# A change to a kernel

A Trainium2 kernel in Tile. Each change is traced through the code before it is run; then its result is given, and at the end why.

## The inputs

From the reference program:

~~~python
D_MODEL = 1024
BATCH = 1
SEQ = 512
DEPTH = 2
N_MIXERS = 2
N_POOL_LAYERS = (DEPTH + 1) // 2
N_ATTN_LAYERS = DEPTH // 2
POOL_WINDOWS = (2, 4, 8, 16)
N_POOL_GROUPS = len(POOL_WINDOWS)
POOL_GC = D_MODEL // N_POOL_GROUPS
HEAD_DIM = 64
N_HEADS = D_MODEL // HEAD_DIM
N_KV_HEADS = 4
N_GROUPS = N_HEADS // N_KV_HEADS
WINDOW = 128
BLOCK = 128
QKV_DIM = (N_HEADS + 2 * N_KV_HEADS) * HEAD_DIM
D_FF = 2816
CONV_W = 3
RMS_EPS = 1e-6
kernel_name = "hybrid_pool_swa_sink_alibi_convffn"
_drawn_inputs = setup_inputs
def setup_inputs(seed: int = 0) -> dict:
    key = jax.random.key(seed)
    ks = jax.random.split(key, 16)
    f32 = jnp.float32
    nrm = lambda k, shape, s: jax.random.normal(k, shape, f32) * s
    return {
        "x": nrm(ks[0], (BATCH, SEQ, D_MODEL), 1.0),
        "pool_w": nrm(ks[1], (N_POOL_LAYERS, N_POOL_GROUPS, POOL_GC, POOL_GC), POOL_GC ** -0.5),
        "pool_b": nrm(ks[2], (N_POOL_LAYERS, N_POOL_GROUPS, POOL_GC), 0.02),
        "pool_scale": 1.0 + nrm(ks[3], (N_POOL_LAYERS, D_MODEL), 0.05),
        "attn_w_qkv": nrm(ks[4], (N_ATTN_LAYERS, D_MODEL, QKV_DIM), D_MODEL ** -0.5),
        "attn_b_qkv": nrm(ks[5], (N_ATTN_LAYERS, QKV_DIM), 0.02),
        "attn_sinks": nrm(ks[6], (N_ATTN_LAYERS, N_HEADS), 0.5),
        "attn_w_o": nrm(ks[7], (N_ATTN_LAYERS, N_HEADS * HEAD_DIM, D_MODEL), (N_HEADS * HEAD_DIM) ** -0.5),
        "norm_mix": 1.0 + nrm(ks[8], (DEPTH, D_MODEL), 0.05),
        "norm_ffn": 1.0 + nrm(ks[9], (DEPTH, D_MODEL), 0.05),
        "ffn_w_in": nrm(ks[10], (DEPTH, D_MODEL, 2 * D_FF), D_MODEL ** -0.5),
        "ffn_conv_w": nrm(ks[11], (DEPTH, CONV_W, 2 * D_FF), CONV_W ** -0.5),
        "ffn_conv_b": nrm(ks[12], (DEPTH, 2 * D_FF), 0.02),
        "ffn_w_out": nrm(ks[13], (DEPTH, D_FF, D_MODEL), D_FF ** -0.5),
        "norm_f": 1.0 + nrm(ks[14], (D_MODEL,), 0.05),
    }
def setup_inputs(seed=0):
    import zlib
    import numpy as np
    out = dict(_drawn_inputs(seed))
    spreads = {}
    factors = {'pool_b': 2.841, 'attn_b_qkv': 4.116, 'attn_sinks': 3.635, 'ffn_conv_b': 3.384}
    for name, (base, spread) in spreads.items():
        noise = np.random.default_rng([zlib.crc32(name.encode()), seed]).standard_normal(out[name].shape)
        drawn = base * np.exp(spread * noise) if base else spread * noise
        out[name] = jnp.asarray(drawn.astype(out[name].dtype))
    for name, factor in factors.items():
        out[name] = (out[name] * factor).astype(out[name].dtype)
    return out
~~~

## The kernel

This version passes the check below. Lines that stand in the diff are not repeated here, as marked.

~~~python
from contextlib import ExitStack
import concourse.bass as bass
import concourse.tile as tile
from concourse import mybir
from concourse._compat import with_exitstack
from concourse.masks import make_identity
F32 = mybir.dt.float32
F32R = mybir.dt.float32r
I32 = mybir.dt.int32
AF = mybir.ActivationFunctionType
ALU = mybir.AluOpType
AX = mybir.AxisListType
P = 128
D = 1024
S = 512
NC = D // P
NT = S // P
WINDOWS = (2, 4, 8, 16)
BW = P + 16
FF = 2816
NF = FF // P
NFH = NF // 2
HD = 64
NH = 16
NKV = 4
EPS = 1e-6
MASKED = -1.0e32
V_PB = 0
V_PS = V_PB + NC
V_NM = V_PS + NC
V_NFF = V_NM + 2 * NC
V_NFIN = V_NFF + 2 * NC
V_BQKV = V_NFIN + NC
V_CW = V_BQKV + 12
V_CB = V_CW + 2 * 3 * 2 * NF
V_BV = V_CB + 2 * 2 * NF
# ... lines 37 to 52 stand in the diff
        T.matmul(ps, lhsT=wh, rhs=xl, start=False, stop=False, **kw)
        T.matmul(ps, lhsT=wl, rhs=xh, start=False, stop=stop, **kw)
    def weights(src, n, name):
        raw = wp.tile([P, 1024], F32, tag="raw", name=f"{name}_raw", bufs=3)
        nc.sync.dma_start(raw[:, :n], src)
        h = wp.tile([P, 1024], F32R, tag="wh", name=f"{name}_h")
        l = wp.tile([P, 1024], F32R, tag="wl", name=f"{name}_l")
        A.activation(h[:, :n], raw[:, :n], AF.Copy)
        V.tensor_tensor(l[:, :n], raw[:, :n], h[:, :n].bitcast(F32), ALU.subtract)
# ... lines 62 to 77 stand in the diff
    def col(i):
# ... lines 79 to 188 stand in the diff
        cw = [col(V_CW + (layer * 3 + t) * 2 * NF + m) for t in range(3)]
        t = fp.tile([P, S], F32, tag="t", name=f"{name}_t", bufs=4)
        A.activation(t, u, AF.Identity, bias=col(V_CB + layer * 2 * NF + m), scale=cw[2])
# ... lines 192 to 306 stand in the diff
            V.scalar_tensor_tensor(vv, ps, r[:, j : j + 1], vec[:, V_BV : V_BV + 256], ALU.mult, ALU.add)
            dh, dl = (t[:, j, : 8 * HD].rearrange("p (n z d) -> p n z d", n=4, z=2)[:, :, 1, :] for t in (vh, vl))
            v4 = vv.rearrange("p (n d) -> p n d", n=4)
            A.activation(dh, v4, AF.Copy)
# ... lines 311 to 391 stand in the diff
                mm3(ps, vw, px, i == 0, i == len(steps) - 1)
            p2 = ps.rearrange("p (a q) -> p a q", a=2)
# ... lines 394 to 426 stand in the diff
    from concourse.bass_utils import run_bass_kernel_spmd
    a = {k: np.asarray(v) for k, v in inputs.items()}
    def cols(v):
        v = v.reshape(-1, v.shape[-1] // P, P)
        return v.transpose(2, 0, 1).reshape(P, -1)
    b_qkv = a["attn_b_qkv"][0]
    vecs = np.concatenate(
        [
            cols(a["pool_b"].reshape(1, D)),
            cols(a["pool_scale"]),
            cols(a["norm_mix"]),
            cols(a["norm_ffn"]),
            cols(a["norm_f"].reshape(1, D)),
            cols(b_qkv.reshape(1, -1)),
            cols(a["ffn_conv_w"].reshape(6, 2 * FF)),
            cols(a["ffn_conv_b"]),
            np.broadcast_to(b_qkv[None, -256:], (P, 256)),
            np.broadcast_to(a["attn_sinks"], (P, NH)),
        ],
        axis=1,
    )
    def tiles(w, k, m):
        n = w.shape[1] // m
        return w.reshape(k, P, n, m).transpose(2, 1, 0, 3).reshape(n, P, k * m)
    x = a["x"][0]
    w_qkv = a["attn_w_qkv"][0]
    kq = tiles(w_qkv[:, :1280], NC, P)
    w_in = np.stack([tiles(w, NC, P).reshape(2, NF, P, D).transpose(1, 0, 2, 3) for w in a["ffn_w_in"]])
    w_out = np.stack([np.stack([tiles(w[i * FF // 2 : (i + 1) * FF // 2], NFH, P) for i in range(2)]) for w in a["ffn_w_out"]])
    arrays = {
        "x_tok": x,
        "x_t": x.reshape(S, NC, P).transpose(2, 1, 0),
        "vecs": vecs,
        "w_pool": a["pool_w"][0].reshape(4, 2, P, 256).transpose(2, 0, 1, 3).reshape(P, 2048),
        "w_kq": np.concatenate([kq[8:], kq[:8]]),
        "w_v": tiles(w_qkv[:, 1280:], NC, 256)[0],
        "w_o": tiles(a["attn_w_o"][0], NC, P),
        "w_in": w_in,
        "w_out": w_out,
    }
# ... lines 467 to 474 stand in the diff
~~~

## The check

Each version is built for the chip and then run in the instruction-level simulator with its race detector on. The run must end, and the outputs must be finite and agree with the reference within bounds. A version can fail by a data race, a semaphore race, a deadlock, NaN or inf, wrong values, a read of memory that it has not written, or a refusal by the build. The simulator fills memory that was never written with NaN and refuses most reads of bytes that still belong to an earlier tile. Tile gives a tile its slot at its first write; tiles of one tag take their slots in the order in which the code first writes them, while other ready work may be reordered; a deadlock over slots is found when the kernel is built. The race detector takes semaphore waits and drains, with what follows from them, as order. Queue order serves between TensorE's matmuls and transposes, except in the row-tile case below; on another engine it does not order a compute instruction's write after an earlier compute instruction's read, whatever the distance. It also counts as data races, when nothing orders them, two engines on one PSUM bank and 32-partition quadrant, reads included; two matmuls from different row tiles of one tiling mode into one bank and quadrant; and two Pool instructions in which different Q7 cores both read or both write the same 16 partitions, the cores being counted from each operand's start partition. A wait on an engine's compute instruction covers its earlier compute instructions. Most reads of SBUF or PSUM bytes last written under another tensor's name are refused, padding included.

## Change 1, to the kernel above

~~~diff
--- before.py
+++ after.py
@@ -37,16 +37,16 @@
 V_SINK = V_BV + 256
 NV = V_SINK + NH
 @with_exitstack
-def trunk(ctx: ExitStack, tc: tile.TileContext, x_tok, x_t, vecs, w_pool, w_kq, w_v, w_o, w_in, w_out, out):
+def trunk(ctx: ExitStack, tc: tile.TileContext, x_tok, x_t, vecs, w_pool, w_kq, w_v, w_o, w_in, w_out, out_a, out_b):
     nc = tc.nc
     V, A, G, T = nc.vector, nc.scalar, nc.gpsimd, nc.tensor
+    PSUM = bass.MemoryType.PSUM
     cst = ctx.enter_context(tc.tile_pool(name="cst", bufs=1))
     wp = ctx.enter_context(tc.tile_pool(name="wp", bufs=4))
     xp = ctx.enter_context(tc.tile_pool(name="xp", bufs=NC))
     sm = ctx.enter_context(tc.tile_pool(name="sm", bufs=2))
-    pp = ctx.enter_context(tc.tile_pool(name="pp", bufs=8, space=bass.MemoryType.PSUM))
-    def psum(name):
-        return pp.tile([P, S], F32, tag="ps", name=name)
+    def bank(pool, tag, n, name):
+        return pool.tile([P, S], F32, tag=tag, name=name, bufs=n)
     def mm3(ps, w, x, start, stop, **kw):
         (wh, wl), (xh, xl) = w, x
         T.matmul(ps, lhsT=wh, rhs=xh, start=start, stop=False, **kw)
@@ -62,16 +62,33 @@
         return h, l
     def part(w, k, m=P):
         return tuple(t[:, k * m : (k + 1) * m] for t in w)
+    def in_weights(layer, j, s):
+        return weights(w_in[layer, j, s], D, f"wi{layer}_{j}_{s}")
+    def out_weights(layer, half, m):
+        w = [
+            weights(w_out[layer, half, m, :, a * P : b * P], (b - a) * P, f"wo{layer}_{half}_{m}_{a}")
+            for a, b in ((0, 6), (6, NFH))
+        ]
+        return [part(w[k // 6], k % 6) for k in range(NFH)]
     first = tc.tile_pool(name="first", bufs=1)
     fst = first.__enter__()
     xt = fst.tile([P, NT, D], F32, name="xt")
     for i in range(NT):
         nc.sync.dma_start(xt[:, i, :], x_tok[i * P : (i + 1) * P, :])
     vec = cst.tile([P, NV], F32, name="vec")
-    nc.sync.dma_start(vec, vecs)
     wpool = []
-    for g in range(4):
-        wpool.append(weights(w_pool[:, g * 512 : (g + 1) * 512], 512, f"wpool{g}"))
+    for g in range(0, 4, 2):
+        raw = fst.tile([P, 1024], F32, name=f"wpool{g}_raw")
+        nc.sync.dma_start(raw, w_pool[:, g * 512 : (g + 2) * 512])
+        if g == 0:
+            nc.sync.dma_start(vec, vecs)
+        for i in range(2):
+            sl = slice(i * 512, (i + 1) * 512)
+            hh = fst.tile([P, 512], F32R, name=f"wpool{g + i}_h")
+            ll = fst.tile([P, 512], F32R, name=f"wpool{g + i}_l")
+            A.activation(hh, raw[:, sl], AF.Copy)
+            V.tensor_tensor(ll, raw[:, sl], hh.bitcast(F32), ALU.subtract)
+            wpool.append((hh, ll))
     h = [xp.tile([P, S], F32, tag="h", name=f"h{c}") for c in range(NC)]
     for c in range(NC):
         nc.sync.dma_start(h[c], x_t[:, c, :])
@@ -79,110 +96,111 @@
         return vec[:, i : i + 1]
     ident = cst.tile([P, P], F32, name="ident")
     make_identity(nc, ident)
+    rc = cst.tile([P, 16], F32, name="rc")
+    for t in range(15):
+        G.memset(rc[:, t : t + 1], 1.0 / (t + 1))
+    band = fst.tile([P, 8, BW], F32, name="band")
+    for g, w in enumerate(WINDOWS):
+        for b in (band[:, 4 + g, :], band[:, g, :]):
+            G.memset(b, 1.0 / w)
+            G.affine_select(b, b, [[1, BW]], ALU.is_ge, 0.0, base=0, channel_multiplier=-1)
+            G.affine_select(b, b, [[-1, BW]], ALU.is_ge, 0.0, base=w - 1, channel_multiplier=1)
+            G.affine_select(b, b, [[1, BW]], ALU.not_equal, 1.0 / w - 1.0, base=0, channel_multiplier=-1)
+        f = band[:, 4 + g, : w - 1]
+        G.affine_select(f, rc[:, : w - 1], [[1, w - 1]], ALU.is_ge, 0.0, base=0, channel_multiplier=-1)
+        G.tensor_tensor(f, f, ident[:, : w - 1], ALU.subtract)
     ones = cst.tile([P, P], F32, name="ones")
     G.memset(ones, 1.0)
-    rc = cst.tile([P, 16], F32, name="rc")
-    G.iota(rc, [[1, 16]], base=1, channel_multiplier=0, allow_small_or_imprecise_dtypes=True)
-    V.reciprocal(rc, rc)
-    rc1 = cst.tile([P, 16], F32, name="rc1")
-    V.tensor_scalar(rc1, rc, -1.0, None, ALU.add)
-    band = fst.tile([P, 8, BW], F32, name="band")
-    for g, w in enumerate(WINDOWS):
-        b = band[:, g, :]
-        G.memset(b, 1.0 / w)
-        G.affine_select(b, b, [[1, BW]], ALU.is_ge, 0.0, base=0, channel_multiplier=-1)
-        G.affine_select(b, b, [[-1, BW]], ALU.is_ge, 0.0, base=w - 1, channel_multiplier=1)
-        G.affine_select(b, b, [[1, BW]], ALU.not_equal, 1.0 / w - 1.0, base=0, channel_multiplier=-1)
-        f = band[:, 4 + g, :]
-        n = w - 1
-        dg = cst.tile([P, 16], F32, name=f"dg{g}")
-        G.affine_select(f[:, :n], rc[:, :n], [[1, n]], ALU.is_gt, 0.0, base=0, channel_multiplier=-1)
-        G.affine_select(dg[:, :n], rc1[:, :n], [[1, n]], ALU.is_equal, 0.0, base=0, channel_multiplier=-1)
-        V.tensor_tensor(f[:, :n], f[:, :n], dg[:, :n], ALU.add)
-        V.tensor_copy(f[:, n:], b[:, n:])
     def rsqrt_mean(dst, ssq, n):
-        v = sm.tile([P, NT], F32, tag="rs_v", name="rs_v")[:, :n]
+        def tmp(k, dt=F32):
+            return sm.tile([P, NT], dt, tag=f"rs_{k}", name=f"rs_{k}", bufs=4)[:, :n]
+        v = tmp("v")
         V.tensor_scalar(v, ssq, 1.0 / D, EPS, ALU.mult, ALU.add)
-        y = sm.tile([P, NT], F32, tag="rs_y", name="rs_y")[:, :n]
-        sh = sm.tile([P, NT], I32, tag="rs_i", name="rs_i")[:, :n]
+        sh = tmp("i", I32)
         V.tensor_scalar(sh, v.bitcast(I32), 1, None, ALU.logical_shift_right)
+        y = tmp("y")
         V.tensor_scalar(y.bitcast(I32), sh, -1.0, float(0x5F3759DF), ALU.mult, ALU.add)
-        t = sm.tile([P, NT], F32, tag="rs_t", name="rs_t")[:, :n]
-        for it in range(4):
-            V.tensor_tensor(t, y, y, ALU.mult)
-            V.tensor_tensor(t, t, v, ALU.mult)
-            V.tensor_scalar(t, t, -0.5, 1.5, ALU.mult, ALU.add)
-            V.tensor_tensor(dst if it == 3 else y, y, t, ALU.mult)
+        V.tensor_scalar(v, v, -0.5, None, ALU.mult)
+        t = tmp("t")
+        for it in range(3):
+            z = dst if it == 2 else y
+            if n == 1:
+                V.tensor_scalar(t, y, y, v, ALU.mult, ALU.mult)
+                V.tensor_scalar(z, t, 1.5, y, ALU.add, ALU.mult)
+            else:
+                V.tensor_tensor(t, y, y, ALU.mult)
+                V.tensor_tensor(t, t, v, ALU.mult)
+                V.scalar_tensor_tensor(z, t, 1.5, y, ALU.add, ALU.mult)
     class Norm:
         def __init__(self, name):
             self.name = name
             self.acc = None
+        def square(self, c, lo, hi):
+            sq = sm.tile([P, S], F32, tag="sq", name=f"{self.name}_sq{c}_{lo}")
+            A.activation(sq[:, lo:hi], h[c][:, lo:hi], AF.Square)
+            return sq
         def add(self, c, lo=0, hi=S):
             if self.acc is None:
                 self.acc = sm.tile([P, S], F32, tag="sqa", name=f"{self.name}_acc", bufs=1)
                 A.activation(self.acc[:, lo:hi], h[c][:, lo:hi], AF.Square)
                 return
-            sq = sm.tile([P, S], F32, tag="sq", name=f"{self.name}_sq{c}")
-            A.activation(sq[:, lo:hi], h[c][:, lo:hi], AF.Square)
-            V.tensor_tensor(self.acc[:, lo:hi], self.acc[:, lo:hi], sq[:, lo:hi], ALU.add)
-        def finish(self, tiles=range(NT)):
-            tiles = list(tiles)
+            sq = self.square(c, lo, hi)
+            G.tensor_tensor(self.acc[:, lo:hi], self.acc[:, lo:hi], sq[:, lo:hi], ALU.add)
+        def stats(self, ps, tiles=range(NT)):
             n = len(tiles)
-            ps = psum(f"{self.name}_ss")
             for i, j in enumerate(tiles):
                 T.matmul(ps[:, 2 * i : 2 * i + 2], lhsT=self.acc[:, j * P : (j + 1) * P], rhs=ones[:, :2], start=True, stop=True)
             r = sm.tile([P, NT], F32, tag="r", name=f"{self.name}_r")
             rsqrt_mean(r[:, :n], ps[:, : 2 * n].rearrange("p (a b) -> p a b", b=2)[:, :, 0], n)
-            pb = psum(f"{self.name}_pb")
+            return r
+        def spread(self, ps, r, tiles=range(NT)):
             for i, j in enumerate(tiles):
                 dg = sm.tile([P, P], F32, tag="rdiag", name=f"{self.name}_d{j}")
                 V.tensor_scalar(dg, ident, r[:, i : i + 1], None, ALU.mult)
-                T.matmul(pb[:, j * P : (j + 1) * P], lhsT=ones, rhs=dg, start=True, stop=True)
+                T.matmul(ps[:, j * P : (j + 1) * P], lhsT=ones, rhs=dg, start=True, stop=True)
             rb = sm.tile([P, S], F32, tag="rb", name=f"{self.name}_rb", bufs=1)
             lo, hi = tiles[0] * P, (tiles[-1] + 1) * P
-            V.tensor_copy(rb[:, lo:hi], pb[:, lo:hi])
-            return r, rb
+            A.activation(rb[:, lo:hi], ps[:, lo:hi], AF.Copy)
+            return rb
     def split_scaled(src, g, name):
         xh = xp.tile([P, S], F32R, tag="xh", name=f"{name}_h")
         xl = xp.tile([P, S], F32R, tag="xl", name=f"{name}_l")
         A.activation(xh, src, AF.Copy, scale=g)
         V.scalar_tensor_tensor(xl, src, g, xh.bitcast(F32), ALU.mult, ALU.subtract)
         return xh, xl
-    r0 = cst.tile([P, NT], F32, name="r0")
-    ss0 = cst.tile([P, NT], F32, name="ss0")
-    pool_ps = [psum(f"pool{c}") for c in range(NC)]
-    for i in range(NT):
-        junk = fst.tile([P, D], F32, tag="junk", name=f"junk{i}")
-        A.activation(junk, xt[:, i, :], AF.Square, accum_out=ss0[:, i : i + 1])
-        rsqrt_mean(r0[:, i : i + 1], ss0[:, i : i + 1], 1)
-        V.tensor_scalar(xt[:, i, :], xt[:, i, :], r0[:, i : i + 1], None, ALU.mult)
-        n = min(BW, S - i * P)
+    def pool_mixer(pp, norm, xs):
+        r0 = cst.tile([P, NT], F32, name="r0")
+        ss0 = cst.tile([P, NT], F32, name="ss0")
+        pool_ps = [bank(pp, *(("ps", 6) if c < 6 else ("aux", 2)), f"pool{c}") for c in range(NC)]
+        for i in range(NT):
+            junk = fst.tile([P, D], F32, tag="junk", name=f"junk{i}")
+            A.activation(junk, xt[:, i, :], AF.Square, accum_out=ss0[:, i : i + 1])
+            rsqrt_mean(r0[:, i : i + 1], ss0[:, i : i + 1], 1)
+            V.tensor_scalar(xt[:, i, :], xt[:, i, :], r0[:, i : i + 1], None, ALU.mult)
+            n = min(BW, S - i * P)
+            for c in range(NC):
+                T.matmul(
+                    pool_ps[c][:, i * P : i * P + n],
+                    lhsT=xt[:, i, c * P : (c + 1) * P],
+                    rhs=band[:, (0 if i else 4) + c // 2, :n],
+                    start=(i == 0),
+                    stop=(i == NT - 1),
+                    skip_group_check=True,
+                )
+        pool_x = [split_scaled(pool_ps[c], col(V_NM + c), f"px{c}") for c in range(NC)]
+        bs = cst.tile([P, NC], F32, name="bs")
+        V.tensor_tensor(bs, vec[:, V_PB : V_PB + NC], vec[:, V_PS : V_PS + NC], ALU.mult)
         for c in range(NC):
-            T.matmul(
-                pool_ps[c][:, i * P : i * P + n],
-                lhsT=xt[:, i, c * P : (c + 1) * P],
-                rhs=band[:, (0 if i else 4) + c // 2, :n],
-                start=(i == 0),
-                stop=(i == NT - 1),
-                skip_group_check=True,
-            )
-    pool_x = [split_scaled(pool_ps[c], col(V_NM + c), f"px{c}") for c in range(NC)]
-    bs = cst.tile([P, NC], F32, name="bs")
-    V.tensor_tensor(bs, vec[:, V_PB : V_PB + NC], vec[:, V_PS : V_PS + NC], ALU.mult)
-    for c in range(NC):
-        A.activation(h[c], h[c], AF.Identity, bias=bs[:, c : c + 1])
-    norm = Norm("n0")
-    xs = []
-    for c in range(NC):
-        g = c // 2
-        ps = psum(f"py{c}")
-        for k in range(2):
-            w = tuple(t[:, k * 256 + (c % 2) * P :][:, :P] for t in wpool[g])
-            mm3(ps, w, pool_x[2 * g + k], k == 0, k == 1)
-        V.scalar_tensor_tensor(h[c], ps, col(V_PS + c), h[c], ALU.mult, ALU.add)
-        xs.append(split_scaled(h[c], col(V_NFF + c), f"f0x{c}"))
-        norm.add(c)
-    first.__exit__(None, None, None)
+            A.activation(h[c], h[c], AF.Identity, bias=bs[:, c : c + 1])
+        for c in range(NC):
+            g = c // 2
+            ps = bank(pp, "ps", 6, f"py{c}")
+            for k in range(2):
+                w = tuple(t[:, k * 256 + (c % 2) * P :][:, :P] for t in wpool[g])
+                mm3(ps, w, pool_x[2 * g + k], k == 0, k == 1)
+            V.scalar_tensor_tensor(h[c], ps, col(V_PS + c), h[c], ALU.mult, ALU.add)
+            xs.append(split_scaled(h[c], col(V_NFF + c), f"f0x{c}"))
+            norm.add(c)
     def conv_chunk(fp, layer, ps, rb, m, name):
         u = fp.tile([P, S], F32, tag="u", name=f"{name}_u", bufs=3)
         V.tensor_tensor(u, ps, rb, ALU.mult)
@@ -192,115 +210,126 @@
         V.scalar_tensor_tensor(t[:, 1:], u[:, : S - 1], cw[1], t[:, 1:], ALU.mult, ALU.add)
         V.scalar_tensor_tensor(t[:, 2:], u[:, : S - 2], cw[0], t[:, 2:], ALU.mult, ALU.add)
         return t
-    def mlp(layer, xs, norm, after):
-        with tc.tile_pool(name=f"fp{layer}", bufs=2) as fp:
-            rb = None
-            for half in range(2):
-                z = []
-                todo = [(j, s) for j in range(half * NFH, (half + 1) * NFH) for s in (1, 0)]
-                groups = [todo[i : i + 4] for i in range(0, 4, 4)] + [[t] for t in todo[4:]]
-                conv = {}
-                for group in groups if half == 0 else [[t] for t in todo]:
-                    ws = [weights(w_in[layer, j, s], D, f"wi{layer}_{j}_{s}") for j, s in group]
-                    pss = [psum(f"u{layer}_{j}_{s}") for j, s in group]
-                    for k in range(NC):
-                        for w, ps in zip(ws, pss):
-                            mm3(ps, part(w, k), xs[k], k == 0, k == NC - 1)
-                    if rb is None:
-                        _, rb = norm.finish()
-                    for (j, s), ps in zip(group, pss):
-                        conv[j, s] = conv_chunk(fp, layer, ps, rb, s * NF + j, f"c{layer}_{j}_{s}")
-                        if s == 1:
-                            gt = conv[j, s]
-                            A.activation(gt, gt, AF.Silu)
-                            continue
-                        zz = fp.tile([P, S], F32, tag="zz", name=f"zz{layer}_{j}")
-                        V.tensor_tensor(zz, conv[j, 0], conv[j, 1], ALU.mult)
-                        zh = fp.tile([P, S], F32R, tag="zh", name=f"zh{layer}_{j}", bufs=NFH + 2)
-                        zl = fp.tile([P, S], F32R, tag="zl", name=f"zl{layer}_{j}", bufs=NFH + 2)
-                        A.activation(zh, zz, AF.Copy)
-                        V.tensor_tensor(zl, zz, zh.bitcast(F32), ALU.subtract)
-                        z.append((zh, zl))
-                if half == 0 or layer == 0:
-                    for m in range(NC):
-                        w = [
-                            weights(w_out[layer, half, m, :, a * P : b * P], (b - a) * P, f"wo{layer}_{half}_{m}_{a}")
-                            for a, b in ((0, 6), (6, 11))
-                        ]
-                        ps = psum(f"y{layer}_{half}_{m}")
-                        for k in range(NFH):
-                            mm3(ps, part(w[k // 6], k % 6), z[k], k == 0, k == NFH - 1)
-                        V.tensor_tensor(h[m], ps, h[m], ALU.add)
-                        if half == 1:
-                            after(fp, m, 0, S)
-                else:
-                    ws = {}
-                    for lo in (0, S // 2):
-                        hi = lo + S // 2
-                        for m in range(NC):
-                            w = [
-                                weights(w_out[layer, half, m, :, a * P : b * P], (b - a) * P, f"wo{layer}_{half}_{m}_{a}_{lo}")
-                                for a, b in ((0, 6), (6, 11))
-                            ]
-                            ps = psum(f"y{layer}_{half}_{m}_{lo}")[:, : hi - lo]
-                            for k in range(NFH):
-                                zz = tuple(t[:, lo:hi] for t in z[k])
-                                mm3(ps, part(w[k // 6], k % 6), zz, k == 0, k == NFH - 1)
-                            V.tensor_tensor(h[m][:, lo:hi], ps, h[m][:, lo:hi], ALU.add)
-                            after(fp, m, lo, hi)
-    norm1 = Norm("n1")
-    xs1 = []
-    def after0(fp, m, lo, hi):
+    def mlp_in(fp, pp, layer, half, xs, norm, rb):
+        todo = [(j, s) for j in range(half * NFH, (half + 1) * NFH) for s in (1, 0)]
+        groups = [[t] for t in todo] if rb is not None else [todo[:4]] + [[t] for t in todo[4:]]
+        z, conv, pend, r = [], {}, [], None
+        for group in groups:
+            ws = [in_weights(layer, j, s) for j, s in group]
+            pss = [bank(pp, "ps", 6, f"u{layer}_{j}_{s}") for j, s in group]
+            for k in range(NC):
+                for w, ps in zip(ws, pss):
+                    mm3(ps, part(w, k), xs[k], k == 0, k == NC - 1)
+            pend += zip(group, pss)
+            if rb is None:
+                if r is None:
+                    r = norm.stats(bank(pp, "aux", 2, f"{norm.name}_ss"))
+                    continue
+                rb = norm.spread(bank(pp, "aux", 2, f"{norm.name}_pb"), r)
+            for (j, s), ps in pend:
+                conv[s] = conv_chunk(fp, layer, ps, rb, s * NF + j, f"c{layer}_{j}_{s}")
+                if s == 1:
+                    A.activation(conv[1], conv[1], AF.Silu)
+                    continue
+                zz = fp.tile([P, S], F32, tag="zz", name=f"zz{layer}_{j}")
+                V.tensor_tensor(zz, conv[0], conv[1], ALU.mult)
+                zh = fp.tile([P, S], F32R, tag="zh", name=f"zh{layer}_{j}", bufs=NFH + 2)
+                zl = fp.tile([P, S], F32R, tag="zl", name=f"zl{layer}_{j}", bufs=NFH + 2)
+                A.activation(zh, zz, AF.Copy)
+                V.tensor_tensor(zl, zz, zh.bitcast(F32), ALU.subtract)
+                z.append((zh, zl))
+            pend = []
+        return z, rb
+    def mlp_out(pp, layer, half, z, after):
+        for m in range(NC):
+            w = out_weights(layer, half, m)
+            ps = bank(pp, "ps", 6, f"y{layer}_{half}_{m}")
+            for k in range(NFH):
+                mm3(ps, w[k], z[k], k == 0, k == NFH - 1)
+            V.tensor_tensor(h[m], ps, h[m], ALU.add)
+            if after is not None:
+                after(m)
+    norm0, norm1, norm2, norm3 = (Norm(f"n{i}") for i in range(4))
+    xs0, xs1, xs2 = [], [], []
+    def after0(m):
         xs1.append(split_scaled(h[m], col(V_NM + NC + m), f"ax{m}"))
         norm1.add(m)
-    mlp(0, xs, norm, after0)
-    norm2 = Norm("n2")
-    xs2 = []
-    with tc.tile_pool(name="ap", bufs=2) as ap:
+    with tc.tile_pool(name="pp0", bufs=6, space=PSUM) as pp:
+        pool_mixer(pp, norm0, xs0)
+        first.__exit__(None, None, None)
+        with tc.tile_pool(name="fp0", bufs=2) as fp:
+            z, rb = mlp_in(fp, pp, 0, 0, xs0, norm0, None)
+            mlp_out(pp, 0, 0, z, None)
+            z, rb = mlp_in(fp, pp, 0, 1, xs0, None, rb)
+            mlp_out(pp, 0, 1, z, after0)
+    with tc.tile_pool(name="ap", bufs=2) as ap, tc.tile_pool(name="pa", bufs=2, space=PSUM) as pa:
         dist = ap.tile([P, 2 * P], F32, name="dist", bufs=1)
         G.iota(dist, [[1, 2 * P]], base=-P, channel_multiplier=-1, allow_small_or_imprecise_dtypes=True)
         G.affine_select(dist, dist, [[-1, 2 * P]], ALU.is_ge, MASKED, base=P, channel_multiplier=1)
         G.affine_select(dist, dist, [[1, 2 * P]], ALU.is_gt, MASKED, base=0, channel_multiplier=-1)
-        def proj(i, name):
-            w = weights(w_kq[i], D, name)
-            ps = psum(f"{name}_ps")
-            return w, ps
-        group = [proj(i, f"kq{i}") for i in range(2)]
+        slopes = [2.0 ** (-8.0 / NH * (i + 1)) for i in range(NH)]
+        qs = ap.tile([P, NC], F32, name="qs", bufs=1)
+        for i in range(NH):
+            G.memset(qs[(i % 2) * HD : (i % 2 + 1) * HD, i // 2 : i // 2 + 1], HD**-0.5 / slopes[i])
+        bqs = ap.tile([P, NC], F32, name="bqs", bufs=1)
+        V.tensor_tensor(bqs, vec[:, V_BQKV : V_BQKV + 8], qs, ALU.mult)
+        vh = ap.tile([P, NT, 9 * HD], F32R, name="vh", bufs=1)
+        vl = ap.tile([P, NT, 9 * HD], F32R, name="vl", bufs=1)
+        for t in (vh, vl):
+            G.memset(t.bitcast(F32), 0.0)
+        def proj(i, ps, ks=range(NC), w=None):
+            w = w or weights(w_kq[i], D, f"kq{i}")
+            for k in ks:
+                mm3(ps, part(w, k), xs1[k], k == 0, k == NC - 1)
+            return w
+        kps = [bank(pa, "s", 3, f"kps{c}") for c in range(2)]
+        kw = [weights(w_kq[i], D, f"kq{i}") for i in range(2)]
         wv = [weights(w_v[:, a * 1024 : (a + 1) * 1024], 1024, f"wv{a}") for a in range(2)]
-        vps = [psum(f"vps{a}") for a in range(2)]
         for k in range(NC):
-            for w, ps in group:
-                mm3(ps, part(w, k), xs1[k], k == 0, k == NC - 1)
+            for c in range(2):
+                proj(c, kps[c], [k], kw[c])
+        vps = [bank(pa, "t", 2, f"vps{a}") for a in range(2)]
         for j in range(NT):
             for k in range(NC):
                 xk = tuple(t[:, j * P : (j + 1) * P] for t in xs1[k])
                 wk = part(wv[k // 4], k % 4, 256)
                 mm3(vps[j // 2][:, (j % 2) * 256 : (j % 2 + 1) * 256], xk, wk, k == 0, k == NC - 1)
-        r, rb = norm1.finish()
+        r = norm1.stats(bank(pa, "s", 3, "n1_ss"))
+        qps = bank(pa, "pj", 2, "q0")
+        proj(2, qps)
+        rb = norm1.spread(bank(pa, "av", 1, "n1_pb"), r)
         ku = []
         for c in range(2):
             u = ap.tile([P, S], F32, name=f"ku{c}", bufs=1)
-            V.tensor_tensor(u, group[c][1], rb, ALU.mult)
+            V.tensor_tensor(u, kps[c], rb, ALU.mult)
             V.tensor_scalar(u, u, col(V_BQKV + 8 + c), None, ALU.add)
             ku.append(u)
-        kz = [[ap.tile([P, S], F32R, name=f"kz{par}{t}", bufs=1) for t in range(2)] for par in range(2)]
-        for par in range(2):
-            for t in kz[par]:
-                G.memset(t[(1 - par) * HD : (2 - par) * HD].bitcast(F32), 0.0)
         def keys(n):
-            par = n % 2
-            src = slice(par * HD, (par + 1) * HD)
-            dst = slice((1 - par) * HD, (2 - par) * HD)
+            src = slice((n % 2) * HD, (n % 2 + 1) * HD)
+            dst = slice((1 - n % 2) * HD, (2 - n % 2) * HD)
             u = ku[n // 2]
-            kh, kl = kz[par]
+            kh = ap.tile([P, S], F32R, tag="kh", name=f"kh{n}")
+            kl = ap.tile([P, S], F32R, tag="kl", name=f"kl{n}")
             A.activation(kh[src], u[src], AF.Copy)
             V.tensor_tensor(kl[src], u[src], kh[src].bitcast(F32), ALU.subtract)
-            A.activation(kz[1 - par][0][dst], u[src], AF.Copy)
-            V.tensor_copy(kz[1 - par][1][dst], kl[src].bitcast(F32))
-        vh = ap.tile([P, NT, 9 * HD], F32R, name="vh", bufs=1)
-        vl = ap.tile([P, NT, 9 * HD], F32R, name="vl", bufs=1)
-        for t in (vh, vl):
-            G.memset(t.bitcast(F32), 0.0)
+            A.activation(kh[dst], u[src], AF.Copy)
+            V.tensor_copy(kl[dst], kl[src].bitcast(F32))
+            return kh, kl
+        def queries(c, ps):
+            u = ap.tile([P, S], F32, tag="qu", name=f"q{c}_u", bufs=1)
+            V.tensor_tensor(u, ps, rb, ALU.mult)
+            A.activation(u, u, AF.Identity, scale=qs[:, c : c + 1], bias=bqs[:, c : c + 1])
+            res = []
+            for par in range(2):
+                src = slice(par * HD, (par + 1) * HD)
+                dst = slice((1 - par) * HD, (2 - par) * HD)
+                t = ap.tile([P, S], F32R, tag="q", name=f"q{c}_{par}", bufs=8)
+                A.activation(t[src], u[src], AF.Copy)
+                V.tensor_tensor(t[dst], u[src], t[src].bitcast(F32), ALU.subtract)
+                res.append(t)
+            return res
+        key = {0: keys(0)}
+        q = {0: queries(0, qps)}
         for j in range(NT):
             ps = vps[j // 2][:, (j % 2) * 256 : (j % 2 + 1) * 256]
             vv = ap.tile([P, 256], F32, tag="vv", name=f"vv{j}", bufs=1)
@@ -311,81 +340,102 @@
             V.tensor_tensor(dl, v4, dh.bitcast(F32), ALU.subtract)
         oh = ap.tile([P, NC, S], F32R, name="oh", bufs=1)
         ol = ap.tile([P, NC, S], F32R, name="ol", bufs=1)
-        bq8 = ap.tile([P, 8], F32, name="bq8", bufs=1)
-        V.tensor_scalar(bq8, vec[:, V_BQKV : V_BQKV + 8], HD**-0.5, None, ALU.mult)
-        def queries(n):
-            res = []
-            for c in (2 * n, 2 * n + 1):
-                w, ps = proj(2 + c, f"q{c}")
-                for k in range(NC):
-                    mm3(ps, part(w, k), xs1[k], k == 0, k == NC - 1)
-                u = ap.tile([P, S], F32, tag="u", name=f"q{c}_u", bufs=1)
-                V.tensor_tensor(u, ps, rb, ALU.mult)
-                V.tensor_scalar(u, u, HD**-0.5, bq8[:, c : c + 1], ALU.mult, ALU.add)
-                qh = ap.tile([P, S], F32R, tag="qh", name=f"qh{c}", bufs=4)
-                ql = ap.tile([P, S], F32R, tag="ql", name=f"ql{c}", bufs=4)
-                A.activation(qh, u, AF.Copy)
-                V.tensor_tensor(ql, u, qh.bitcast(F32), ALU.subtract)
-                res.append((qh, ql))
-            return res
-        def attend(n, b, q):
-            nk = 1 if b == 0 else 2
-            k0 = P if b == 0 else 0
-            w = nk * P
+        wo_w, wo_ps = {}, {}
+        def fill_q(c):
+            st = {}
+            for k in range(NC):
+                if k == 0:
+                    st["ps"] = bank(pa, "pj", 2, f"q{c}")
+                    st["w"] = None
+                st["w"] = proj(2 + c, st["ps"], [k], st["w"])
+                if k == NC - 1:
+                    q[c] = queries(c, st["ps"])
+                yield
+        def wo_steps(m, ks):
+            for k in ks:
+                mm3(wo_ps[m], part(wo_w[m], k), (oh[:, k, :], ol[:, k, :]), k == 0, k == NC - 1)
+                yield
+        def fill_wo(m, tag, ks):
+            if m not in wo_w:
+                wo_w[m] = weights(w_o[m], D, f"wo{m}")
+                wo_ps[m] = bank(pa, *tag, f"ao{m}")
+            yield from wo_steps(m, ks)
+        def work():
+            for c in range(1, NC):
+                for _ in fill_q(c):
+                    yield 0
+            for m, ks in ((0, range(4)), (1, range(4)), (0, range(4, 6)), (1, range(4, 6))):
+                yield 2 * ks.stop
+                for _ in fill_wo(m, ("pj", 2), ks):
+                    yield 2 * ks.stop
+            for m in range(2, 5):
+                yield NU
+                for _ in fill_wo(m, ("s", 3), range(6)):
+                    yield NU
+        units = [(n, b) for n in range(NKV) for b in range(NT)]
+        NU = len(units)
+        todo = work()
+        need, done = [0], [0]
+        def fill(upto, have):
+            while done[0] < upto and need[0] <= have:
+                need[0] = next(todo, 100)
+                done[0] += 1
+        def scores(n, b):
+            w = P if b == 0 else 2 * P
             neg = ap.tile([P, 4], F32, tag="neg", name=f"neg{n}{b}", bufs=3)
             den = ap.tile([P, 4], F32, tag="den", name=f"den{n}{b}", bufs=3)
+            es = ap.tile([P, 4], F32, tag="es", name=f"es{n}{b}", bufs=3)
+            sink = vec[:, V_SINK + 4 * n : V_SINK + 4 * n + 4]
+            kk = max(b - 1, 0) * P
             sc = []
             for pr in range(2):
-                ps = psum(f"s{n}{b}{pr}")
-                st = ap.tile([P, 2, 2 * P], F32, tag="sc", name=f"sc{n}{b}{pr}", bufs=4)
+                ps = bank(pa, "s", 3, f"s{n}{b}{pr}")
+                st = ap.tile([P, 2, 2 * P], F32, tag="sc", name=f"sc{n}{b}{pr}", bufs=6)
                 for par in range(2):
-                    hd = 4 * n + 2 * pr + par
+                    i = 2 * pr + par
                     o = ps[:, par * 256 : par * 256 + 256]
-                    kh, kl = kz[par]
-                    kk = max(b - 1, 0) * P
-                    mm3(
-                        o,
-                        tuple(t[:, b * P : (b + 1) * P] for t in q[pr]),
-                        tuple(t[:, kk : kk + 256] for t in (kh, kl)),
-                        True,
-                        True,
+                    qt = q[2 * n + pr][par][:, b * P : (b + 1) * P]
+                    for x, kt in enumerate(key[n]):
+                        T.matmul(o, lhsT=qt, rhs=kt[:, kk : kk + 256], start=x == 0, stop=x == 1)
+                    V.tensor_tensor_reduce(
+                        out=st[:, par, :w],
+                        in0=o[:, :w],
+                        in1=dist[:, 2 * P - w :],
+                        scale=slopes[4 * n + i],
+                        scalar=sink[:, i : i + 1],
+                        op0=ALU.add,
+                        op1=ALU.max,
+                        accum_out=neg[:, i : i + 1],
                     )
-                    slope = 2.0 ** (-8.0 / NH * (hd + 1))
-                    V.scalar_tensor_tensor(st[:, par, :w], dist[:, k0 : k0 + w], slope, o[:, :w], ALU.mult, ALU.add)
-                V.tensor_reduce(neg[:, 2 * pr : 2 * pr + 2], st[:, :, :w], AX.X, ALU.max)
                 sc.append(st)
-            sink = vec[:, V_SINK + 4 * n : V_SINK + 4 * n + 4]
-            V.tensor_tensor(neg, neg, sink, ALU.max)
             V.tensor_scalar(neg, neg, -1.0, None, ALU.mult)
-            es = ap.tile([P, 4], F32, tag="es", name=f"es{n}{b}", bufs=3)
             V.tensor_tensor(es, neg, sink, ALU.add)
             A.activation(es, es, AF.Exp)
-            for pr in range(2):
-                for par in range(2):
-                    i = 2 * pr + par
-                    A.activation(sc[pr][:, par, :w], sc[pr][:, par, :w], AF.Exp, bias=neg[:, i : i + 1], accum_out=den[:, i : i + 1])
+            heads = [sc[i // 2][:, i % 2, :w] for i in range(4)]
+            for i, t in enumerate(heads):
+                A.activation(t, t, AF.Exp, bias=neg[:, i : i + 1], accum_out=den[:, i : i + 1])
             V.tensor_tensor(den, den, es, ALU.add)
             V.reciprocal(den, den)
-            for pr in range(2):
-                for par in range(2):
-                    i = 2 * pr + par
-                    V.tensor_scalar(sc[pr][:, par, :w], sc[pr][:, par, :w], den[:, i : i + 1], None, ALU.mult)
+            for i, t in enumerate(heads):
+                G.tensor_scalar(t, t, den[:, i : i + 1], 1.0, ALU.mult, ALU.mult)
+            return sc
+        def transposed(n, b, sc):
             pt = []
-            for kb in range(nk):
-                ps = psum(f"t{n}{b}{kb}")
-                for pr in range(2):
-                    for par in range(2):
-                        i = 2 * pr + par
-                        T.transpose(ps[:, i * P : (i + 1) * P], sc[pr][:, par, kb * P : (kb + 1) * P], ident)
+            for kb in range(1 if b == 0 else 2):
+                ps = bank(pa, "t", 2, f"t{n}{b}{kb}")
+                for i in range(4):
+                    T.transpose(ps[:, i * P : (i + 1) * P], sc[i // 2][:, i % 2, kb * P : (kb + 1) * P], ident)
                 th = ap.tile([P, S], F32R, tag="th", name=f"th{n}{b}{kb}")
                 tl = ap.tile([P, S], F32R, tag="tl", name=f"tl{n}{b}{kb}")
                 A.activation(th, ps, AF.Copy)
                 V.tensor_tensor(tl, ps, th.bitcast(F32), ALU.subtract)
                 pt.append((th, tl))
-            ps = psum(f"o{n}{b}")[:, : 2 * P]
-            steps = [(kb, par) for kb in range(nk) for par in range(2)]
+            return pt
+        def weighted(n, b, pt):
+            ps = bank(pa, "av", 1, f"o{n}{b}")[:, : 2 * P]
+            steps = [(kb, par) for kb in range(len(pt)) for par in range(2)]
             for i, (kb, par) in enumerate(steps):
-                j = b - nk + 1 + kb
+                j = b - len(pt) + 1 + kb
                 c0 = (2 * n + 1) * HD - par * HD
                 vw = tuple(t[:, j, c0 : c0 + P] for t in (vh, vl))
                 px = tuple(t.rearrange("p (a z q) -> p a z q", a=2, z=2)[:, :, par, :] for t in pt[kb])
@@ -394,33 +444,98 @@
             dh, dl = (t[:, 2 * n : 2 * n + 2, b * P : (b + 1) * P] for t in (oh, ol))
             A.activation(dh, p2, AF.Copy)
             V.tensor_tensor(dl, p2, dh.bitcast(F32), ALU.subtract)
-        q = queries(0)
-        for n in range(NKV):
-            nxt = queries(n + 1) if n + 1 < NKV else None
-            keys(n)
-            for b in range(NT):
-                attend(n, b, q)
-            q = nxt
+        fill(2 * NC, 0)
+        sc, pt = {}, {}
+        for i in range(NU + 3):
+            base = 2 * NC + i * 3.4
+            have = max(i - 3, 0) if i < NU else NU
+            if i < NU:
+                n, b = units[i]
+                if b == 0:
+                    fill((2 * n + 1) * NC, 0)
+                sc[i] = scores(n, b)
+                if b == 2 and n + 1 < NKV:
+                    key[n + 1] = keys(n + 1)
+            fill(base + 3.4 / 3, have)
+            if 0 <= i - 3 < NU:
+                weighted(*units[i - 3], pt.pop(i - 3))
+                have += 1
+            fill(base + 2 * 3.4 / 3, have)
+            if 0 <= i - 2 < NU:
+                pt[i - 2] = transposed(*units[i - 2], sc.pop(i - 2))
+            fill(base + 3.4, have)
+        fill(1000, NU)
         for m in range(NC):
-            w = weights(w_o[m], D, f"wo{m}")
-            ps = psum(f"ao{m}")
-            for k in range(NC):
-                mm3(ps, part(w, k), (oh[:, k, :], ol[:, k, :]), k == 0, k == NC - 1)
-            V.tensor_tensor(h[m], ps, h[m], ALU.add)
+            for _ in fill_wo(m, ("t", 2), range(6, NC) if m in wo_w else range(NC)):
+                pass
+            V.tensor_tensor(h[m], wo_ps[m], h[m], ALU.add)
             xs2.append(split_scaled(h[m], col(V_NFF + NC + m), f"f1x{m}"))
             norm2.add(m)
-    norms = {0: Norm("n3"), S // 2: Norm("n4")}
-    def after1(fp, m, lo, hi):
-        nm = norms[lo]
-        nm.add(m, lo, hi)
-        if m < NC - 1:
-            return
-        _, rb = nm.finish(range(lo // P, hi // P))
-        for c in range(NC):
-            o = fp.tile([P, S // 2], F32, tag="o", name=f"o{c}_{lo}", bufs=4)
-            V.scalar_tensor_tensor(o, h[c][:, lo:hi], col(V_NFIN + c), rb[:, lo:hi], ALU.mult, ALU.mult)
-            nc.sync.dma_start(out[c, :, lo:hi], o)
-    mlp(1, xs2, norm2, after1)
+    HS = S // 2
+    with tc.tile_pool(name="fp1", bufs=2) as fp:
+        with tc.tile_pool(name="pp1", bufs=6, space=PSUM) as pp:
+            z, rb = mlp_in(fp, pp, 1, 0, xs2, norm2, None)
+            mlp_out(pp, 1, 0, z, None)
+            z, rb = mlp_in(fp, pp, 1, 1, xs2, None, rb)
+        with tc.tile_pool(name="pt", bufs=2, space=PSUM) as pp:
+            tok = [[bank(pp, "tok", 4, f"tok{j}_{a}") for a in range(2)] for j in range(2)]
+            hg = [fp.tile([P, S], F32, tag="hg", name=f"hg{m}", bufs=NC) for m in range(NC)]
+            def chunk(m, w, lo, hi):
+                ps = bank(pp, "y", 2, f"y1_1_{m}_{lo}")[:, lo:hi]
+                for k in range(NFH):
+                    mm3(ps, w[k], tuple(t[:, lo:hi] for t in z[k]), k == 0, k == NFH - 1)
+                V.tensor_tensor(h[m][:, lo:hi], ps, h[m][:, lo:hi], ALU.add)
+                G.tensor_scalar(hg[m][:, lo:hi], h[m][:, lo:hi], col(V_NFIN + m), 1.0, ALU.mult, ALU.mult)
+            def turn(m):
+                for j in range(2):
+                    o = tok[j][m // 4][:, (m % 4) * P : (m % 4 + 1) * P]
+                    T.transpose(o, hg[m][:, HS + j * P : HS + (j + 1) * P], ident)
+            NB = NC - 2
+            for m in range(NB):
+                chunk(m, out_weights(1, 1, m), 0, S)
+                norm3.add(m)
+                if m:
+                    turn(m - 1)
+            w = {m: out_weights(1, 1, m) for m in range(NB, NC)}
+            for m in range(NB, NC):
+                chunk(m, w[m], 0, HS)
+                norm3.add(m, 0, HS)
+                if m == NB:
+                    turn(NB - 1)
+            chunk(NB, w[NB], HS, S)
+            norm3.add(NB, HS, S)
+            ra = norm3.stats(bank(pp, "aux", 2, "n3a_ss"), range(2))
+            chunk(NB + 1, w[NB + 1], HS, S)
+            sq = norm3.square(NB + 1, HS, S)
+            rb = norm3.spread(bank(pp, "aux", 2, "n3a_pb"), ra, range(2))
+            for c in range(NC):
+                o = fp.tile([P, HS], F32, tag="o", name=f"o{c}", bufs=4)
+                G.tensor_tensor(o, hg[c][:, :HS], rb[:, :HS], ALU.mult)
+                nc.sync.dma_start(out_a[c], o)
+            turn(NB)
+            ps = bank(pp, "aux", 2, "n3b_ss")
+            for x, t in enumerate((norm3.acc, sq)):
+                for j in range(2):
+                    T.matmul(
+                        ps[:, 2 * j : 2 * j + 2],
+                        lhsT=t[:, HS + j * P : HS + (j + 1) * P],
+                        rhs=ones[:, :2],
+                        start=x == 0 and j == 0,
+                        stop=x == 1,
+                        skip_group_check=True,
+                    )
+            turn(NB + 1)
+            r = sm.tile([P, NT], F32, tag="r", name="n3b_r")
+            for j in range(2):
+                rsqrt_mean(r[:, j : j + 1], ps[:, 2 * j : 2 * j + 1], 1)
+            for j in range(2):
+                for a in range(2):
+                    o = fp.tile([P, S], F32, tag="u", name=f"ob{j}{a}", bufs=3) if a else fp.tile([P, S], F32, tag="t", name=f"ob{j}{a}", bufs=4)
+                    if a:
+                        A.activation(o, tok[j][a], AF.Copy, scale=r[:, j : j + 1])
+                    else:
+                        V.tensor_scalar(o, tok[j][a], r[:, j : j + 1], None, ALU.mult)
+                    nc.sync.dma_start(out_b[j * P : (j + 1) * P, a * S : (a + 1) * S], o)
 def kernel(**inputs):
     import numpy as np
     import concourse.bacc as bacc
@@ -467,8 +582,10 @@
     arrays = {k: np.ascontiguousarray(v) for k, v in arrays.items()}
     nc = bacc.Bacc("TRN2", target_bir_lowering=False, num_devices=1)
     args = [nc.dram_tensor(k, v.shape, mybir.dt.from_np(v.dtype), kind="ExternalInput").ap() for k, v in arrays.items()]
-    out = nc.dram_tensor("out", (NC, P, S), F32, kind="ExternalOutput").ap()
+    out_a = nc.dram_tensor("out_a", (NC, P, S // 2), F32, kind="ExternalOutput").ap()
+    out_b = nc.dram_tensor("out_b", (S // 2, D), F32, kind="ExternalOutput").ap()
     with tile.TileContext(nc) as tc:
-        trunk(tc, *args, out)
+        trunk(tc, *args, out_a, out_b)
     r = run_bass_kernel_spmd(nc, [arrays], core_ids=[0])
-    return np.asarray(r.results[0]["out"]).reshape(D, S).T.reshape(1, S, D)
+    a, b = (np.asarray(r.results[0][k]) for k in ("out_a", "out_b"))
+    return np.concatenate([a.reshape(D, S // 2).T, b], axis=0).reshape(1, S, D)
~~~

### Trace

1. Hunks in order.
   - Signature: `out` splits into `out_a` and `out_b`. The 8-bank `pp` becomes `bank(pool, tag, n, name)`.
   - Weights: pool weights move to `fst` tiles, and `in_weights` and `out_weights` are added.
   - Constants: `rc` comes from memsets, and `band` is built wholly on Pool.
   - Norm: `rsqrt_mean` takes 3 rounds, accumulation moves to Pool, and `finish` splits into `stats` and `spread`.
   - `pool_mixer` uses `ps`/6 and `aux`/2. `mlp_in` defers into `pend`.
   - Attention: tags `s`/3, `t`/2, `pj`/2, `av`/1; packed `q`, keys duplicated in both halves, `tensor_tensor_reduce`, a generator of filler work, and a 3-deep pipeline.
   - Tail: `hg`, `tok`/4, `y`/2, `aux`/2, token-major second half.
   - Host: two outputs joined.

2. PSUM banks: pp0 6+2=8; pa 3+2+2+1=8; pp1 6+2=8; pt 4+2+2=8. A [P,512] fp32 tile is one 2 KiB bank, so each phase takes exactly eight.

3. Band. Row 4+g, columns t<w-1, takes `rc[:, t]`=1/(t+1) where t-p>=0, then subtracts `ident`. The early tokens average t+1 items minus self, as before. `rc[:, 15]` is unwritten, but the widest read is `rc[:, :15]`. Columns from w-1 on come from the same four Pool steps as row g.

4. `rsqrt_mean`. v becomes -0.5v after `sh` has read it. For n==1, t=y*y*v, then z=(t+1.5)*y. Relative error runs about 3e-2, 2e-3, 5e-6, then rounding level, so three rounds serve.

5. Default tags. Do `hh`, `ll` and `raw` in `fst` (bufs=1) share one slot while all are live? The running code's `ku` tiles all use variable `u` with bufs=1, distinct names, and stay live together. Distinct names therefore give distinct slots.

6. Pool order. `first.__exit__` now runs inside pp0's `with`. One pool is SBUF and the other PSUM; within SBUF, `first` is still the newest. Whether the builder wants one global stack is not printed, so a small risk stays.

7. `mlp_in`. Group 0 has 4 banks and makes `r`; group 1 has one more, so `pend` holds 5 of 6 `ps` banks. `spread` then sets `rb`, and all five drain. Pairs arrive as s=1 then s=0, so `conv[1]` is the partner of each `conv[0]`; the fifth is s=1 and waits for the next group. Four `wh` slots cover group 0, and the fifth weight waits on its matmuls.

8. Score algebra. `q` is scaled by 0.125/slope, bias alike through `bqs`. The reduce forms (o+dist)*slope, with the max seeded by `sink`. MASKED times 2^-8 is still about -4e29, and exp gives 0. `t[src]` holds q high and `t[dst]` q low; `kh` holds k high in both halves, `kl` k low. The two 128-row matmuls give all four products. The pair starts with `start=x == 0`; the other head's group in that bank is already complete, and clearing bits leaves data alone, as the Trainium skill's PSUM page says. DVE has one PSUM input there, `o`; `dist` is SBUF. For b=0, `dist[:, 128:]` is the old k0=P slice.

9. `q` slots, 8 tiles = four chunks. `fill(16,0)` makes q1, q2. Before n=1, `fill(24)` makes q3. q4 completes at step 32, reached in i=4's second fill (31.87); q0 was last read at i=3. q5 completes at i=6, q6 at i=9, q7 at i=11, each with its slot's reader already written. At n=3, q6 and q7 exist.

10. Filler needs. `wo` k<4 needs units 0..7; yield is 8 and `have` is i-3 before `weighted`. k=4,5 needs 12 units; yield is 12. For i>=16 `have` is NU although three units are missing. Is unwritten `oh` read? m=2..4 use `range(6)` only, and units 0..11 are done. The exhausted generator returns 100, which stops `fill(1000, NU)`. k=6,7 run after the loop.

11. `wh` has 4 slots, yet `wo_w[0..4]` are five open weights. Does wo4 wait forever for wo0? wo0's k=6,7 matmuls read `oh`, which comes from `sc`, `th`, `t` and `av`, none needing a `wp` slot or wo4. First writes on `wh` stay in order wo3, wo4, wo5. wo4's split waits while the ready wo0 matmuls go ahead. There is no dependency cycle, given the stated reordering of ready work; it is the most exposed spot for D.

12. Other rotations. `sc` 6 = three units: `scores(i)` with i-1 and i-2 live, i-3 read at i-1. `th`/`tl` 2: `weighted(i-3)` precedes `transposed(i-2)`. `kh` 2: keys n+1 replaces n-1. `av`: `n1_pb` is copied out before the first `o`. The `s` banks for m=2..4 come after the last scores; `pj` holds wo0, wo1 after q7.

13. SBUF bytes in the attention phase, small tiles padded to 32.
    - wp 12288+16384+16384=45056; xp 3*16384=49152.
    - sm 4096+2048+2048+1024+64+512=9792.
    - cst 2784+512+512+64+96=3968. Fixed: 107968.
    - ap: dist 1024, qs/bqs 64, vh/vl 18432, ku 4096, kh/kl 8192, qu 2048, q 16384, vv 1024, oh/ol 32768, small 288, sc 12288, th/tl 8192 = 104800.
    - Total 212768 against about 212,800 bytes: only some tens of bytes spare. A hidden 32-byte constant would still fit.
    - fp1 is 71680+16384+4096=92160, less than ap.

14. Pool operands. `qs` memsets start at partitions 0 and 64 and cover 64 partitions each, so among these memsets no two cores write the same 16 partitions. `G.tensor_scalar` and `G.tensor_tensor` touch SBUF only, `sc`, `hg`, `h`, `acc`, `rb` among them.

15. Tail. Four `wh` slots hold the two last weight pairs. acc[:, :256] has all eight chunks before `stats`. The second half has m=0..6 in `acc` and m=7 in `sq`. In `n3b_ss` only the first matmul starts; j=1 finds clear bits and overwrites, then x=1 adds. `turn` covers m=0..7 before the scaling. `out_a` is [D,256] transposed, `out_b` token-major; the concatenation gives 512 rows.

16. Weighing. No certain fault was met. The residual risks are the five open `wh` tiles against four slots, the thin SBUF margin, the pool exit order, and the pointer seed in `tensor_tensor_reduce`. The riskiest access is the `wo` read of `oh`, closed by the gates 8, 12 and NU together with `range(6)` and the deferred `range(6, NC)`. The forecast is a pass.

Verdict before the run: it passes the check (chance of passing: 76 in 100).

### Result

The version passed the check.

## Why change 1 passed

A near version read memory that it had not written, or went out of bounds:

~~~text
RuntimeError: Attempt to read data for sbuf tensor oh_3415 (id: 550) accessed memory that's potentially conflicting with
  - zl0_18_2421 (line 237, id: 397)
  - zl0_19_2502 (line 237, id: 410)
~~~

From that version to this one (the hunks that bear on the fault; one other is left out):

~~~diff
--- before.py
+++ after.py
@@ -356,19 +356,28 @@
                 mm3(wo_ps[m], part(wo_w[m], k), (oh[:, k, :], ol[:, k, :]), k == 0, k == NC - 1)
                 yield
-        def fill_wo(m, tag):
-            wo_w[m] = weights(w_o[m], D, f"wo{m}")
-            wo_ps[m] = bank(pa, *tag, f"ao{m}")
-            yield from wo_steps(m, range(6))
+        def fill_wo(m, tag, ks):
+            if m not in wo_w:
+                wo_w[m] = weights(w_o[m], D, f"wo{m}")
+                wo_ps[m] = bank(pa, *tag, f"ao{m}")
+            yield from wo_steps(m, ks)
         def work():
             for c in range(1, NC):
-                yield from fill_q(c)
-            for m in range(2):
-                yield from fill_wo(m, ("pj", 2))
+                for _ in fill_q(c):
+                    yield 0
+            for m, ks in ((0, range(4)), (1, range(4)), (0, range(4, 6)), (1, range(4, 6))):
+                yield 2 * ks.stop
+                for _ in fill_wo(m, ("pj", 2), ks):
+                    yield 2 * ks.stop
             for m in range(2, 5):
-                yield from fill_wo(m, ("s", 3))
+                yield NU
+                for _ in fill_wo(m, ("s", 3), range(6)):
+                    yield NU
+        units = [(n, b) for n in range(NKV) for b in range(NT)]
+        NU = len(units)
         todo = work()
-        done = [0]
-        def fill(upto):
-            while done[0] < upto and next(todo, 0) is None:
+        need, done = [0], [0]
+        def fill(upto, have):
+            while done[0] < upto and need[0] <= have:
+                need[0] = next(todo, 100)
                 done[0] += 1
         def scores(n, b):
@@ -436,34 +445,28 @@
             A.activation(dh, p2, AF.Copy)
             V.tensor_tensor(dl, p2, dh.bitcast(F32), ALU.subtract)
-        fill(2 * NC)
-        units = [(n, b) for n in range(NKV) for b in range(NT)]
+        fill(2 * NC, 0)
         sc, pt = {}, {}
-        NU = len(units)
         for i in range(NU + 3):
-            base = 2 * NC + i * 4
+            base = 2 * NC + i * 3.4
+            have = max(i - 3, 0) if i < NU else NU
             if i < NU:
                 n, b = units[i]
                 if b == 0:
-                    fill((2 * n + 2) * NC)
+                    fill((2 * n + 1) * NC, 0)
                 sc[i] = scores(n, b)
                 if b == 2 and n + 1 < NKV:
                     key[n + 1] = keys(n + 1)
-            fill(base + 1)
+            fill(base + 3.4 / 3, have)
             if 0 <= i - 3 < NU:
                 weighted(*units[i - 3], pt.pop(i - 3))
-            fill(base + 2)
+                have += 1
+            fill(base + 2 * 3.4 / 3, have)
             if 0 <= i - 2 < NU:
                 pt[i - 2] = transposed(*units[i - 2], sc.pop(i - 2))
-            fill(base + 4)
-        fill(1000)
+            fill(base + 3.4, have)
+        fill(1000, NU)
         for m in range(NC):
-            if m in wo_w:
-                for _ in wo_steps(m, range(6, NC)):
-                    pass
-            else:
-                for _ in fill_wo(m, ("t", 2)):
-                    pass
-                for _ in wo_steps(m, range(6, NC)):
-                    pass
+            for _ in fill_wo(m, ("t", 2), range(6, NC) if m in wo_w else range(NC)):
+                pass
             V.tensor_tensor(h[m], wo_ps[m], h[m], ALU.add)
             xs2.append(split_scaled(h[m], col(V_NFF + NC + m), f"f1x{m}"))
~~~

The change runs part of the output projection as filler inside the attention pipeline, so the place most likely to break is `(oh[:, k, :], ol[:, k, :])` being read before `weighted` writes it. `dh` covers `2 * n : 2 * n + 2`, so k<4 needs units 0..7 and k=4,5 need units 8..11. The rule is the checker's: most reads of bytes never written, or still another tile's, are refused.

The gate is `yield 2 * ks.stop` ahead of each stage, tested by `need[0] <= have`, with `have += 1` only after `weighted`. The values 8 and 12 match the unit counts. m=2..4 wait for NU and use `range(6)`; k=6,7 follow `fill(1000, NU)`.

The near version had no gate: `yield from wo_steps(m, range(6))` under `fill(base + 1)`. Steps 57 to 60 are k=0..3 of m=0. Step 61, k=4, falls in i=11's first fill (60+1), when only units 0..7 are written. The message refuses a read of `oh` over bytes of `zl0_18` and `zl0_19`, from the earlier MLP; the k=4 matmul is the likely reader, since no pair is named.

Apart from this fault, a plain `start=x == 0` in the `n3b_ss` loop would let j=1 clear j=0's bits, so x=1 would overwrite j=0's sum (PSUM page; not run). `x == 0 and j == 0` avoids it.

On a chip. No chip run of this version is shown, and a pass in the simulator leaves that open.

The trace in hindsight. Step 10 decided it, with the gates 8 and 12 recounted as right; step 15 correctly closed the shared-bank sum.

Step 9 is false at "`fill(24)` makes q3": q3 completes at step 24 in i=2's first fill (22.8+1.13=23.93), so `fill((2 * n + 1) * NC, 0)` at i=4 adds nothing. Its counts for q4 to q7 hold. Step 10's "For i>=16 `have` is NU although three units are missing" holds only at the start of i=16; two are missing at i=17 and one at i=18. The byte totals of step 13 recount exactly.

Steps 5, 6 and 11 rested on inference about the builder, as did the reduce form in step 8. The pass settles pool exit order, the five open `wh` tiles, the fit in SBUF and the reduce seed for this checker.

To carry over. When matmuls over a shared tile are moved into filler work of a pipeline, count for each slice which units write it and compare that with the gate at the earliest trip that can issue the read. When two column groups interleave in one PSUM bank and quadrant, check that no matmul after the first one there starts.
